# A change to a kernel

A Trainium2 kernel in raw Bass for eight cores. Each change is traced through the code before it is run; then its result is given, and at the end why.

## The inputs

From the reference program:

~~~python
D_MODEL = 1024
BATCH = 8
SEQ = 4096
DEPTH = 1
CHUNK = 64
SUB = 16
N_SUB = CHUNK // SUB
HG_DK = 128
HG_HEADS = D_MODEL // HG_DK
HG_DV = D_MODEL // HG_HEADS
HG_WIDTH = HG_HEADS * HG_DK
HG_VWIDTH = HG_HEADS * HG_DV
CONV_WIDTH = D_MODEL
CONV_TAPS = 31
FFN_HIDDEN = -(-8 * D_MODEL // (3 * 256)) * 256
DEEPNORM_ALPHA = (2 * DEPTH) ** 0.25
DEEPNORM_BETA = (8 * DEPTH) ** -0.25
LN_EPS = 1e-5
IN_WIDTH = 2 * HG_WIDTH + 2 * HG_VWIDTH + 2 * CONV_WIDTH + 2 * D_MODEL
IN_SPLITS = [HG_WIDTH,
             2 * HG_WIDTH,
             2 * HG_WIDTH + HG_VWIDTH,
             2 * HG_WIDTH + 2 * HG_VWIDTH,
             2 * HG_WIDTH + 2 * HG_VWIDTH + CONV_WIDTH,
             2 * HG_WIDTH + 2 * HG_VWIDTH + 2 * CONV_WIDTH,
             2 * HG_WIDTH + 2 * HG_VWIDTH + 2 * CONV_WIDTH + D_MODEL]
kernel_name = "hgrn2_conformer_conv_gated_hybrid"
def setup_inputs(seed: int = 0) -> dict:
    key = jax.random.key(seed)
    ks = jax.random.split(key, 20)
    f32 = jnp.float32
    def nrm(k, shape, scale):
        return jax.random.normal(k, shape, f32) * scale
    return {
        "x": jax.random.normal(ks[0], (BATCH, SEQ, D_MODEL), f32),
        "w_in": nrm(ks[1], (DEPTH, D_MODEL, IN_WIDTH), D_MODEL ** -0.5),
        "lb_param": nrm(ks[2], (DEPTH + 1, HG_WIDTH), 0.1),
        "hg_norm_g": 1.0 + nrm(ks[3], (DEPTH, HG_DV), 0.01),
        "w_hg_out": nrm(ks[4], (DEPTH, HG_VWIDTH, D_MODEL), HG_VWIDTH ** -0.5),
        "conv_w": nrm(ks[5], (DEPTH, CONV_TAPS, CONV_WIDTH), CONV_TAPS ** -0.5),
        "conv_b": nrm(ks[6], (DEPTH, CONV_WIDTH), 0.01),
        "conv_ln_g": 1.0 + nrm(ks[7], (DEPTH, CONV_WIDTH), 0.01),
        "conv_ln_b": nrm(ks[8], (DEPTH, CONV_WIDTH), 0.01),
        "w_conv_out": nrm(ks[9], (DEPTH, CONV_WIDTH, D_MODEL), CONV_WIDTH ** -0.5),
        "w_out": nrm(ks[10], (DEPTH, D_MODEL, D_MODEL), D_MODEL ** -0.5 * DEEPNORM_BETA),
        "ln1_g": 1.0 + nrm(ks[11], (DEPTH, D_MODEL), 0.01),
        "ln1_b": nrm(ks[12], (DEPTH, D_MODEL), 0.01),
        "w_ffn_in": nrm(ks[13], (DEPTH, D_MODEL, 2 * FFN_HIDDEN), D_MODEL ** -0.5),
        "w_ffn_out": nrm(ks[14], (DEPTH, FFN_HIDDEN, D_MODEL), FFN_HIDDEN ** -0.5 * DEEPNORM_BETA),
        "ln2_g": 1.0 + nrm(ks[15], (DEPTH, D_MODEL), 0.01),
        "ln2_b": nrm(ks[16], (DEPTH, D_MODEL), 0.01),
    }
~~~

## The kernel

This version passes the check below.

~~~python
import numpy as np
from contextlib import ExitStack
import concourse.bass as bass
import concourse.mybir as mybir
from concourse.bass_utils import run_bass_kernel_spmd
F32 = mybir.dt.float32
BF16 = mybir.dt.bfloat16
AF = mybir.ActivationFunctionType
ALU = mybir.AluOpType
D = 1024
NH = 8
FFN = 2816
NJJ = FFN // 128
TAPS = 31
IN_W = 8192
ALPHA = 2.0 ** 0.25
LN_EPS = 1e-5
RMS_EPS = LN_EPS * 128.0
N_CORES = 8
SEQ = 4096
TS = 512
NST = SEQ // TS
GRAN = 256
ACT_SETS = {AF.Tanh: "A", AF.Silu: "A", AF.Ln: "B", AF.Exp: "B", AF.Sigmoid: "C"}
XLAT = 0.40
ACT_PEN = 2.6
DMA_RATE = 220000.0
class Prog:
    ENGS = ("pe", "act", "dve", "pool", "sp")
    SAME_SYNC = ("act", "dve", "pool")
    def __init__(self):
        self.ops = []
        self.lastw = {}
        self.readers = {}
        self.dsem_count = {}
        self.dsem_last = {}
        self.epoch = 0
    def add(self, eng, fn, reads=(), writes=(), dsem=None, dur=0.3, lat=0.0, tbl=None, nbytes=0, after=()):
        i = len(self.ops)
        deps = set(after)
        for r in reads:
            w = self.lastw.get(r)
            if w is not None:
                deps.add(w)
        for w_ in writes:
            lw = self.lastw.get(w_)
            if lw is not None:
                deps.add(lw)
            deps.update(self.readers.get(w_, ()))
        for r in reads:
            self.readers.setdefault(r, []).append(i)
        for w_ in writes:
            self.lastw[w_] = i
            self.readers[w_] = []
        deps.discard(i)
        op = dict(eng=eng, fn=fn, deps=deps, dsem=dsem, sig=False, dval=None, ep=self.epoch,
                  dur=dur, lat=lat, tbl=tbl, nbytes=nbytes)
        if dsem is not None:
            if dsem in self.dsem_last:
                deps.add(self.dsem_last[dsem])
            self.dsem_last[dsem] = i
            self.dsem_count[dsem] = self.dsem_count.get(dsem, 0) + 16
            op["dval"] = self.dsem_count[dsem]
        self.ops.append(op)
        return i
    def list_schedule(self):
        ops = self.ops
        n = len(ops)
        body = [i for i in range(n) if ops[i]["fn"] is not None]
        tailops = [i for i in range(n) if ops[i]["fn"] is None]
        succ = [[] for _ in range(n)]
        indeg = [0] * n
        for i in body:
            for d in ops[i]["deps"]:
                succ[d].append(i)
                indeg[i] += 1
        blev = [0.0] * n
        for i in reversed(body):
            m = 0.0
            for j in succ[i]:
                if blev[j] > m:
                    m = blev[j]
            op = ops[i]
            blev[i] = m + op["dur"] + op["lat"] + op["nbytes"] / DMA_RATE
        ready_t = [0.0] * n
        finish = [0.0] * n
        eng_free = {e: 0.0 for e in self.ENGS}
        dma_free = 0.0
        cur_tbl = None
        ready = {e: [] for e in self.ENGS}
        for i in body:
            if indeg[i] == 0:
                ready[ops[i]["eng"]].append(i)
        order = []
        left = len(body)
        while left:
            best = None
            for e in self.ENGS:
                lst = ready[e]
                if not lst:
                    continue
                t_e = max(eng_free[e], min([ready_t[i] for i in lst]))
                if best is None or t_e < best[0]:
                    best = (t_e, e)
            t_e, e = best
            lst = ready[e]
            cands = [i for i in lst if ready_t[i] <= t_e + 1e-9]
            if e == "act":
                i = max(cands, key=lambda q: (blev[q] - (ACT_PEN if (ops[q]["tbl"] not in (None, cur_tbl)) else 0.0), -q))
            else:
                i = max(cands, key=lambda q: (blev[q], -q))
            lst.remove(i)
            op = ops[i]
            dur = op["dur"]
            if e == "act" and op["tbl"] is not None and op["tbl"] != cur_tbl:
                dur += 1.3
                cur_tbl = op["tbl"]
            eng_free[e] = t_e + dur
            if op["dsem"] is not None:
                dma_free = max(dma_free, t_e + dur) + op["nbytes"] / DMA_RATE
                finish[i] = dma_free + op["lat"]
            else:
                finish[i] = t_e + dur + op["lat"]
            order.append(i)
            left -= 1
            for j in succ[i]:
                indeg[j] -= 1
                lat = 0.0 if ops[j]["eng"] == e and op["dsem"] is None else XLAT
                if finish[i] + lat > ready_t[j]:
                    ready_t[j] = finish[i] + lat
                if indeg[j] == 0:
                    ready[ops[j]["eng"]].append(j)
        order += tailops
        remap = {old: new for new, old in enumerate(order)}
        newops = [ops[i] for i in order]
        for op in newops:
            op["deps"] = {remap[d] for d in op["deps"]}
        self.ops = newops
        self.est_makespan = max(finish) if finish else 0.0
    def finalize(self):
        ops = self.ops
        for op in ops:
            keep = set()
            latest = {}
            for d in op["deps"]:
                dop = ops[d]
                if dop["dsem"] is not None:
                    keep.add(d)
                elif dop["eng"] != op["eng"] or op["eng"] in self.SAME_SYNC:
                    if d > latest.get(dop["eng"], -1):
                        latest[dop["eng"]] = d
            for d in latest.values():
                ops[d]["sig"] = True
                keep.add(d)
            op["deps"] = keep
        cnt = {}
        for op in ops:
            if op["dsem"] is None and op["sig"]:
                k = (op["eng"], op["ep"])
                cnt[k] = cnt.get(k, 0) + 1
                op["sval"] = cnt[k]
        self.max_sval = max(cnt.values()) if cnt else 0
        waited = {e: {} for e in self.ENGS}
        for op in ops:
            need = {}
            for d in op["deps"]:
                dop = ops[d]
                if dop["dsem"] is not None:
                    key, val = ("d", dop["dsem"]), dop["dval"]
                else:
                    key, val = ("e", (dop["eng"], dop["ep"])), dop["sval"]
                if val > need.get(key, 0):
                    need[key] = val
            w = waited[op["eng"]]
            waits = []
            for key, val in need.items():
                if val > w.get(key, 0):
                    w[key] = val
                    waits.append((key, val))
            op["waits"] = waits
    def emit(self, block, esems, dsems):
        handles = {"pe": block.tensor, "act": block.scalar, "dve": block.vector,
                   "pool": block.gpsimd, "sp": block.sync}
        for ename in self.ENGS:
            myops = [op for op in self.ops if op["eng"] == ename]
            if not myops:
                continue
            def body(eng, myops=myops, ename=ename):
                for op in myops:
                    for (kind, k), val in op["waits"]:
                        eng.wait_ge(dsems[k] if kind == "d" else esems[k], val)
                    if op["fn"] is None:
                        continue
                    inst = op["fn"](eng)
                    if op["dsem"] is not None:
                        inst.then_inc(dsems[op["dsem"]], 16)
                    elif op["sig"]:
                        inst.then_inc(esems[(ename, op["ep"])], 1)
            handles[ename](body)
class V:
    def __init__(self, ap, k):
        self.ap = ap
        self.k = k
    def r(self, pat, **kw):
        return V(self.ap.rearrange(pat, **kw), self.k)
    def bc(self, axis, shape):
        return V(self.ap.unsqueeze(axis).broadcast_to(shape), self.k)
class Tl:
    def __init__(self, nc, name, base, off, shape, dt):
        assert off % GRAN == 0
        self.esz = 4 if dt == F32 else 2
        n = 1
        for s in shape:
            n *= s
        self.bytes = n * self.esz
        self.off = off
        self.h = nc.alloc_sbuf_tensor_at("sb_" + name, [128] + list(shape), dt, offset=base + off)
        self.idx = np.arange(n).reshape(shape)
        self.cache = {}
    def __getitem__(self, sl):
        if not isinstance(sl, tuple):
            sl = (sl,)
        tag = str(sl)
        if tag not in self.cache:
            e = (self.off + self.idx[sl].ravel() * self.esz) // GRAN
            self.cache[tag] = [("m", int(g)) for g in np.unique(e)]
        return V(self.h[(slice(None),) + sl], self.cache[tag])
    def all(self):
        return self[tuple(slice(None) for _ in self.idx.shape)]
def fsz(ap):
    n = 1
    for d in ap.shape[1:]:
        n *= d
    return n
NPP = 64
NCST = 128 + 4 + TS
def build_nc():
    nc = bass.Bass("TRN2", target_bir_lowering=False)
    def din(name, shape):
        return nc.dram_tensor(name, shape, F32, kind="ExternalInput").ap()
    x_d = din("x", [SEQ, D])
    xt_d = din("xt", [NST, 128, 8 * TS])
    w1_d = din("w1", [NH, 6, 128, 1024])
    tp_d = din("tp", [8, 4, 128, 2048])
    wm_d = din("wm", [8, 128, 4 * 1024])
    wo_d = din("w_out", [D, D])
    f1_d = din("wf1", [NJJ, 128, 2048])
    f2_d = din("w_ffn_out", [FFN, D])
    pp_d = din("pp", [128, NPP])
    lnp_d = din("lnp", [128, 4, D])
    cst_d = din("cst", [128, NCST])
    out_d = nc.dram_tensor("out", [SEQ, D], F32, kind="ExternalOutput").ap()
    yD = nc.dram_tensor("yD", [8, 128, SEQ], F32, kind="Internal").ap()
    onD = nc.dram_tensor("onD", [128, NH, SEQ], BF16, kind="Internal").ap()
    mxD = nc.dram_tensor("mxD", [NST, 128, 8, TS], BF16, kind="Internal").ap()
    f1D = nc.dram_tensor("f1D", [NJJ, 128, 2048], BF16, kind="Internal").ap()
    P = Prog()
    es = ExitStack()
    with es:
        base = (nc.sbuf_base + 255) // 256 * 256
        room = nc.sbuf_usable_end - base
        K = 1024
        def tile(name, off, shape, dt):
            t = Tl(nc, name, base, int(off), shape, dt)
            assert t.off + t.bytes <= room, (name, t.off + t.bytes, room)
            return t
        class Bump:
            def __init__(self, at, end):
                self.at, self.end = int(at), int(end)
            def __call__(self, name, shape, dt):
                t = tile(name, self.at, shape, dt)
                self.at += (t.bytes + GRAN - 1) // GRAN * GRAN
                assert self.at <= self.end, (name, self.at, self.end)
                return t
        top = room // GRAN * GRAN
        c = Bump(0, 7 * K)
        identB = c("identB", [128], BF16)
        ones128 = c("ones128", [128], BF16)
        ones1024 = c("ones1024", [128], BF16)
        cst = c("cst", [NCST], F32)
        pp = c("pp", [NPP], F32)
        lbt = c("lbt", [4, NH], F32)
        st6 = [c(f"st{i}", [12], F32) for i in range(2)]
        mvs = [c(f"mv{i}", [2], F32) for i in range(2)]
        lgs = [c(f"lg{i}", [1], F32) for i in range(2)]
        rss = [c(f"rs{i}", [1], F32) for i in range(2)]
        mask = cst[0:128]
        e_rms = cst[128:129]
        e_ln = cst[129:130]
        e_ln4 = cst[130:131]
        scanmask = cst[132:132 + TS]
        xT = tile("xT", 7 * K, [NST, 8, TS], BF16)
        b = Bump(71 * K, top)
        NW = 10
        Wr = [b(f"W{i}", [8, 128], BF16) for i in range(NW)]
        Tp = [b(f"Tp{i}", [8, 2, 128], BF16) for i in range(4)]
        U2 = b("U2", [32, 129], BF16)
        Y2 = b("Y2", [32, 128], F32)
        YT = [b(f"YT{i}", [1024], F32) for i in range(4)]
        conv_end = b.at
        F = [[b(f"F{i}_{p}", [TS], F32) for i in range(4)] for p in range(2)]
        Qp = [b(f"Qp{p}", [4, 128], BF16) for p in range(2)]
        Qx = [b(f"Qx{p}", [4, 64], BF16) for p in range(2)]
        Kb = [b(f"Kb{p}", [4, 192], BF16) for p in range(2)]
        K2 = [b(f"Kc{p}", [4, 128], BF16) for p in range(2)]
        og = [b(f"og{p}", [TS], BF16) for p in range(2)]
        vt = [b(f"vt{p}", [4, 128], BF16) for p in range(2)]
        Kt = [b(f"Kt{p}", [4, 128], BF16) for p in range(2)]
        Tb = [b(f"Tb{p}", [4, 128], BF16) for p in range(2)]
        Eb = [b(f"Eb{p}", [4], F32) for p in range(2)]
        Am = [b(f"Am{p}", [4, 128], BF16) for p in range(2)]
        osq = [b(f"osq{p}", [TS], BF16) for p in range(2)]
        rso = [b(f"rso{p}", [TS], F32) for p in range(2)]
        onb = [b(f"onb{p}", [TS], BF16) for p in range(4)]
        sgl = [b(f"sgl{p}", [TS], F32) for p in range(2)]
        ub = [b(f"ub{p}", [TS], BF16) for p in range(2)]
        NY = 11
        b2 = Bump(Tp[0].off, conv_end)
        yr = [b2(f"y{i}", [TS], F32) for i in range(NY)]
        cbf = [b2(f"cbf{i}", [TS], BF16) for i in range(2)]
        csq = [b2(f"csq{i}", [TS], BF16) for i in range(2)]
        cmean = b2("cmean", [TS], F32)
        cvar = b2("cvar", [TS], F32)
        cmsq = b2("cmsq", [TS], F32)
        un = [b2(f"un{i}", [8, TS], BF16) for i in range(2)]
        on = b2("on", [8, TS], BF16)
        wj = [tile(f"wj{i}", 71 * K + i * 8 * K, [4, 8, 128], BF16) for i in range(2)]
        b2 = Bump(conv_end, top)
        wj += [b2(f"wj{i}", [4, 8, 128], BF16) for i in range(2, 8)]
        mix = [b2(f"mix{i}", [TS], BF16) for i in range(4)]
        sab = [[b2(f"sab{i}_{q}", [TS], F32) for q in range(2)] for i in range(2)]
        wout = tile("wout", 7 * K, [8, D], BF16)
        wf2 = tile("wf2", 23 * K, [NJJ, D], BF16)
        lnt = tile("lnt", 71 * K, [4, D], F32)
        R = [tile(f"R{i}", Tp[0].off + i * 4 * K, [D], F32) for i in range(4)]
        mxi = [tile(f"mxi{i}", Tp[0].off + 16 * K + i * 8 * K, [8, TS], BF16) for i in range(2)]
        NF = 6
        f1r = [tile(f"f1r{i}", Tp[0].off + 32 * K + i * 4 * K, [2, 8, 128], BF16) for i in range(NF)]
        b3 = Bump(conv_end, top)
        actb = b3("actb", [NJJ, TS], BF16)
        hT = [b3(f"hT{i}", [8, TS], BF16) for i in range(2)]
        R += [b3(f"R{i}", [D], F32) for i in range(4, 8)]
        hb = [b3(f"hb{i}", [D], BF16) for i in range(2)]
        sg3 = [tile(f"sg{i}", 67 * K + i * 2 * K, [TS], F32) for i in range(2)]
        sg3 += [tile(f"sg{i}", 83 * K + i * 2 * K, [TS], F32) for i in range(2, 4)]
        psb = [es.enter_context(nc.psum_tensor(f"psb{i}", [128, 512], F32)) for i in range(8)]
        NEP = 8
        esems = {(e, ep): es.enter_context(nc.semaphore(f"s_{e}_{ep}"))
                 for e in ("pe", "act", "dve", "pool") for ep in range(NEP)}
        block = es.enter_context(nc.Block())
        def ks(*vs):
            out = []
            for v in vs:
                out += v.k
            return out
        def mm(out, lhsT, rhs, start, stop):
            o, l, r = out.ap, lhsT.ap, rhs.ap
            return P.add("pe", lambda e: e.matmul(o, lhsT=l, rhs=r, start=start, stop=stop), ks(lhsT, rhs), out.k,
                         dur=max(60, fsz(r)) / 2400.0 + 0.003, lat=0.15)
        def tr(out, in_):
            o, i, d = out.ap, in_.ap, identB.all().ap
            P.add("pe", lambda e: e.transpose(o, i, d), ks(in_, identB.all()), out.k, dur=0.06, lat=0.15)
        def act(out, in_, func, scale=None, bias=None):
            kw = {}
            rd = list(in_.k)
            ptr = 0
            for nm, v in (("scale", scale), ("bias", bias)):
                if v is None:
                    continue
                if isinstance(v, V):
                    kw[nm] = v.ap
                    rd += v.k
                    ptr += 1
                else:
                    kw[nm] = v
            o, i = out.ap, in_.ap
            return P.add("act", lambda e: e.activation(out=o, in_=i, func=func, **kw), rd, out.k,
                         dur=0.19 + fsz(o) / 1200.0 + 0.09 * ptr, tbl=ACT_SETS.get(func))
        def edur(eng, n, rate):
            return 0.16 + n / 960.0 / rate if eng == "dve" else 0.2 + n * 2.2 / 1200.0
        def tt(out, a, b_, op, eng="dve", rate=1.0):
            o, x, y = out.ap, a.ap, b_.ap
            return P.add(eng, lambda e: e.tensor_tensor(out=o, in0=x, in1=y, op=op), ks(a, b_), out.k,
                         dur=edur(eng, fsz(o), rate))
        def ts(out, a, s1, s2, op0, op1, eng="dve", rate=1.4):
            rd = list(a.k)
            sc = []
            for s in (s1, s2):
                if isinstance(s, V):
                    rd += s.k
                    sc.append(s.ap)
                else:
                    sc.append(s)
            o, x = out.ap, a.ap
            return P.add(eng, lambda e: e.tensor_scalar(out=o, in0=x, scalar1=sc[0], scalar2=sc[1], op0=op0, op1=op1),
                         rd, out.k, dur=(edur(eng, fsz(o), rate) if eng == "dve" else 0.2 + fsz(o) * 1.2 / 1200.0))
        def stt(out, a, s, b_, op0, op1):
            rd = ks(a, b_)
            if isinstance(s, V):
                rd += s.k
                sv = s.ap
            else:
                sv = s
            o, x, y = out.ap, a.ap, b_.ap
            return P.add("dve", lambda e: e.scalar_tensor_tensor(out=o, in0=x, scalar=sv, in1=y, op0=op0, op1=op1),
                         rd, out.k, dur=0.19 + fsz(o) / 960.0)
        def cp(out, in_, eng="dve", rate=1.0):
            if eng == "act":
                return act(out, in_, AF.Copy)
            o, i = out.ap, in_.ap
            return P.add(eng, lambda e: e.tensor_copy(out=o, in_=i), in_.k, out.k,
                         dur=(edur(eng, fsz(o), rate) if eng == "dve" else 0.2 + fsz(o) * 1.2 / 1200.0))
        def memset(out, val, eng="dve"):
            o = out.ap
            return P.add(eng, lambda e: e.memset(o, val), [], out.k, dur=0.1 + fsz(o) / 960.0)
        def vtr(out, in_):
            o, i = out.ap, in_.ap
            return P.add("dve", lambda e: e.transpose(out=o, in_=i), in_.k, out.k, dur=0.16 + fsz(o) / 960.0)
        dnames = []
        def dma(eng, out, in_, reads, writes, dsem, nbytes, after=()):
            if dsem not in dnames:
                dnames.append(dsem)
            return P.add(eng, lambda e: e.dma_start(out=out, in_=in_), reads, writes, dsem=dsem,
                         dur=(0.9 if eng == "pool" else 0.08), lat=2.0, nbytes=nbytes, after=after)
        def load(t, src, dsem, nbytes, cast=False, reads=(), after=()):
            return dma("pool" if cast else "sp", t.ap, src, list(reads), t.k, dsem, nbytes, after)
        ps_free = list(range(8))
        def newps():
            assert ps_free, "out of PSUM banks"
            i = ps_free.pop(0)
            return i
        def relps(*ids):
            for i in ids:
                assert i not in ps_free
                ps_free.append(i)
        def pv(i, a=0, z=512):
            return V(psb[i][:, a:z], [("ps", i)])
        def pv3(i, n):
            return V(psb[i][:].rearrange("p (a b) -> p a b", a=n), [("ps", i)])
        ctr = {}
        def ring(lst, name):
            i = ctr.get(name, 0)
            ctr[name] = i + 1
            return lst[i % len(lst)], i % len(lst)
        load(cst.all(), cst_d, "c0", 128 * NCST * 4)
        load(pp.all(), pp_d, "c1", 128 * NPP * 4)
        def wload(h, q):
            t, i = ring(Wr, "W")
            load(t.all(), w1_d[h, q].rearrange("p (k n) -> p k n", k=8), f"w{i}", 128 * 4096, cast=True)
            return t
        Wh = {}
        def xload(t, pieces):
            n = 8 // pieces
            for i in range(pieces):
                src = xt_d[t].rearrange("p (k n) -> p k n", k=8)[:, i * n:(i + 1) * n, :]
                load(xT[t, i * n:(i + 1) * n, :], src, f"x{t}_{i}", 128 * n * TS * 4, cast=True)
        Wh[("h", 0)] = [wload(0, 0)]
        xload(0, 4)
        Wh[("h", 0)] += [wload(0, q) for q in (1, 2, 3)]
        Wh[("g", 0)] = [wload(0, q) for q in (4, 5)]
        for t in range(1, NST):
            xload(t, 1)
        one = sgl[0]
        memset(one[0:128], 1.0 / 128.0)
        cp(ones128.all(), one[0:128])
        memset(one[128:256], 1.0 / 1024.0)
        cp(ones1024.all(), one[128:256])
        idf = sgl[1]
        memset(idf.all(), 0.0)
        memset(U2[:, 0:1], 0.0)
        memset(Tb[0][0, :], 0.0)
        from_cst = V(cst.h[:, 0:128], cst[0:128].k)
        up = one[256:384]
        cp(up, from_cst)
        tt(idf[1:128], V(cst.h[:, 1:128], mask.k), V(cst.h[:, 0:127], mask.k), ALU.subtract)
        cp(idf[0:1], V(cst.h[:, 0:1], mask.k))
        cp(identB.all(), idf[0:128])
        lb0, lb1 = pp[0:8], pp[8:16]
        gn = pp[16:17]
        tt(lbt[3, :], lb0, lb1, ALU.subtract)
        act(lbt[0, :], lbt[3, :], AF.Sigmoid)
        ts(lbt[1, :], lbt[0, :], -0.5, 0.5, ALU.mult, ALU.add)
        ts(lbt[2, :], lbt[0, :], 0.5, -0.5, ALU.mult, ALU.add)
        ts(lbt[3, :], lbt[0, :], 0.5, 0.5, ALU.mult, ALU.add)
        def cbv(j):
            return pp[24 + j:25 + j]
        def cgv(j):
            return pp[32 + j:33 + j]
        def cbbv(j):
            return pp[40 + j:41 + j]
        last_pe = [0]
        def front(s):
            h, t = divmod(s, 8)
            p = s % 2
            if t == 0 and ("h", h) not in Wh:
                Wh[("h", h)] = [wload(h, q) for q in range(4)]
            wq, wf, wo, wi = Wh[("h", h)]
            F0, F1, F2, F3 = F[p]
            for (w, dst, fn) in ((wf, F1, AF.Tanh), (wq, F0, AF.Silu), (wo, og[p], AF.Silu)):
                ps = newps()
                for kc in range(8):
                    last_pe[0] = mm(pv(ps), w[kc, :], xT[t, kc, :], kc == 0, kc == 7)
                    if kc == 3:
                        yield
                act(dst.all(), pv(ps), fn, scale=(0.5 if fn == AF.Tanh else None))
                relps(ps)
                yield
                if fn == AF.Tanh:
                    act(F2.all(), F1.all(), AF.Ln, scale=lbt[1, h:h + 1], bias=lbt[3, h:h + 1])
                    ts(F3.all(), F1.all(), lbt[2, h:h + 1], lbt[1, h:h + 1], ALU.mult, ALU.add, eng="pool")
                    o, m, i2 = F1.all().ap, scanmask.ap, F2.all().ap
                    P.add("dve", lambda e, o=o, m=m, i2=i2: e.tensor_tensor_scan(
                        out=o, data0=m, data1=i2, initial=0.0, op0=ALU.mult, op1=ALU.add),
                        ks(scanmask, F2.all()), F1.all().k, dur=1.2)
            ps = newps()
            for tl in range(4):
                for kc in range(8):
                    mm(pv(ps, tl * 128, tl * 128 + 128), xT[t, kc, tl * 128:tl * 128 + 128], wi[kc, :],
                       kc == 0, kc == 7)
                if tl % 2 == 1:
                    yield
            cp(vt[p].all(), pv3(ps, 4))
            relps(ps)
            act(F2.all(), F1.all(), AF.Exp)
            yield
            f2v = V(F2.h[:].rearrange("p (b q) -> p b q", b=4), F2.all().k)
            e1 = V(f2v.ap[:, :, 63], F2.all().k)
            e2 = V(f2v.ap[:, :, 127], F2.all().k)
            tt(Qp[p].all(), V(F0.h[:].rearrange("p (b q) -> p b q", b=4), F0.all().k), f2v, ALU.mult)
            tt(Eb[p].all(), e1, e2, ALU.mult, eng="pool")
            tt(Qx[p].all(), Qp[p][:, 64:128], e1.bc(2, [128, 4, 64]), ALU.mult)
            act(F0.all(), F1.all(), AF.Exp, scale=-1.0)
            yield
            kv = Kb[p]
            kout = V(kv.h[:].rearrange("p b (s q) -> p b s q", s=3)[:, :, 0:3:2, :], kv.all().k)
            tt(kout, V(F3.h[:].rearrange("p (b s q) -> p b s q", b=4, s=2), F3.all().k),
               V(F0.h[:].rearrange("p (b s q) -> p b s q", b=4, s=2), F0.all().k), ALU.mult)
            yield
            tt(kv[:, 64:128], kv[:, 0:64], e1.bc(2, [128, 4, 64]), ALU.mult, eng="pool")
            tt(K2[p].all(), kv[:, 64:192], e2.bc(2, [128, 4, 128]), ALU.mult, eng="pool")
            yield
        def back(s):
            h, t = divmod(s, 8)
            p = s % 2
            ps = newps()
            psv = V(psb[ps][:].bitcast(BF16), [("ps", ps)])
            for bb in range(4):
                tr(V(psv.ap[:, bb * 128:bb * 128 + 128], psv.k), K2[p][bb, :])
            cp(Kt[p].all(), V(psv.ap[:, 0:512].rearrange("p (a b) -> p a b", a=4), psv.k), eng="act")
            relps(ps)
            yield
            psA = newps()
            for bb in range(4):
                for hf in range(2):
                    c0 = bb * 128 + hf * 64
                    mm(pv(psA, c0, c0 + 64), Kb[p][bb, hf * 64:hf * 64 + 128], Qp[p][bb, hf * 64:hf * 64 + 64], True, True)
            tt(Am[p].all(), pv3(psA, 4), mask.bc(1, [128, 4, 128]), ALU.mult)
            relps(psA)
            yield
            psK = newps()
            for bb in range(4):
                mm(pv(psK, bb * 128, bb * 128 + 128), Kt[p][bb, :], vt[p][bb, :], True, True)
            yield
            for bb in range(4):
                if bb == 3 and t == 7:
                    if s < 63:
                        memset(Tb[1 - p][0, :], 0.0)
                    continue
                dst = Tb[p][bb + 1, :] if bb < 3 else Tb[1 - p][0, :]
                stt(dst, Tb[p][bb, :], Eb[p][bb:bb + 1], pv(psK, bb * 128, bb * 128 + 128), ALU.mult, ALU.add)
                if bb % 2 == 1:
                    yield
            relps(psK)
            yield
            psO = newps()
            for bb in range(4):
                c0 = bb * 128
                mm(pv(psO, c0, c0 + 128), vt[p][bb, :], Am[p][bb, :], True, False)
                mm(pv(psO, c0, c0 + 64), Tb[p][bb, :], Qp[p][bb, 0:64], False, False)
                mm(pv(psO, c0 + 64, c0 + 128), Tb[p][bb, :], Qx[p][bb, :], False, True)
            act(osq[p].all(), pv(psO), AF.Square)
            yield
            psM = newps()
            mm(pv(psM), ones128.all(), osq[p].all(), True, True)
            act(rso[p].all(), pv(psM), AF.Ln, bias=e_rms)
            relps(psM)
            yield
            act(rso[p].all(), rso[p].all(), AF.Exp, scale=-0.5)
            tt(rso[p].all(), rso[p].all(), og[p].all(), ALU.mult, eng="pool")
            yield
            ob, oi = ring(onb, "onb")
            stt(ob.all(), pv(psO), gn, rso[p].all(), ALU.mult, ALU.mult)
            relps(psO)
            dma("sp", onD[:, h, t * TS:(t + 1) * TS], ob.all().ap, ob.all().k, [("onD", t, h)], f"on{oi}", 128 * TS * 2)
            yield
        tpq = {}
        def glu(k):
            j, t = divmod(k, 8)
            if t == 0 and ("g", j) not in Wh:
                Wh[("g", j)] = [wload(j, 4), wload(j, 5)]
            if t == 5:
                tpq[j] = []
                for q in range(4):
                    tl, i = ring(Tp, "Tp")
                    load(tl.all(), tp_d[j, q].rearrange("p (c s n) -> p c s n", c=8, s=2), f"tp{i}", 128 * 8192, cast=True)
                    tpq[j].append(tl)
            wv, wg = Wh[("g", j)]
            pG, pV = newps(), newps()
            for (ps, w) in ((pG, wg), (pV, wv)):
                for kc in range(8):
                    mm(pv(ps), w[kc, :], xT[t, kc, :], kc == 0, kc == 7)
                    if kc % 4 == 3:
                        yield
            sg, _ = ring(sgl, "sgl")
            act(sg.all(), pv(pG), AF.Tanh, scale=0.5)
            u, _ = ring(ub, "ub")
            stt(u.all(), sg.all(), 1.0, pv(pV), ALU.add, ALU.mult)
            relps(pG, pV)
            yield
            vtr(U2[:, 1 + 16 * t:17 + 16 * t].r("p c q -> p q c"), u.all())
            yield
        def conv(j):
            for c4 in range(8):
                ps = newps()
                tpt = tpq[j][c4 // 2]
                for i in range(4):
                    cc = c4 * 4 + i
                    ci = cc % 8
                    mm(pv(ps, i * 128, i * 128 + 128), tpt[ci, 0, :], U2[cc, 1:129], True, False)
                    mm(pv(ps, i * 128, i * 128 + 128), tpt[ci, 1, :], U2[cc, 0:128], False, True)
                act(Y2[c4 * 4:c4 * 4 + 4, :], pv3(ps, 4), AF.Copy, scale=0.5)
                relps(ps)
                yield
            for q4 in range(4):
                yt, yi = ring(YT, "YT")
                vtr(yt.all(), Y2[:, q4 * 32:q4 * 32 + 32].r("p c q -> p q c"))
                dma("sp", yD[j][:, q4 * 1024:q4 * 1024 + 1024], yt.all().ap, yt.all().k,
                    [("yD", j, 2 * q4), ("yD", j, 2 * q4 + 1)], f"yt{yi}", 128 * 4096)
                yield
        def merged(gens):
            gens = list(gens)
            while gens:
                for g in list(gens):
                    try:
                        next(g)
                    except StopIteration:
                        gens.remove(g)
                        continue
                    yield
        def run(gens):
            for _ in merged(gens):
                pass
        def chain(*gens):
            for g in gens:
                yield from g
        def cast_f1(i, after):
            dma("pool", f1D[i], f1_d[i], [], [("f1D", i)], f"cf{i % 4}", 128 * 12288, after=[after])
        def lnconv(t):
            ys = []
            for j in range(8):
                yt, i = ring(yr, "yr")
                load(yt.all(), yD[j][:, t * TS:(t + 1) * TS], f"y{i}", 128 * TS * 4, reads=[("yD", j, t)])
                ys.append(yt)
            yield
            p1, p2 = newps(), newps()
            for j in range(8):
                cb_, _ = ring(cbf, "cbf")
                cs_, _ = ring(csq, "csq")
                ts(cb_.all(), ys[j].all(), cbv(j), None, ALU.add, ALU.bypass)
                act(cs_.all(), ys[j].all(), AF.Square, bias=cbv(j))
                mm(pv(p1), ones1024.all(), cb_.all(), j == 0, j == 7)
                mm(pv(p2), ones1024.all(), cs_.all(), j == 0, j == 7)
                yield
            cp(cmean.all(), pv(p1), eng="act")
            act(cmsq.all(), pv(p1), AF.Square)
            relps(p1)
            tt(cvar.all(), pv(p2), cmsq.all(), ALU.subtract)
            relps(p2)
            act(cvar.all(), cvar.all(), AF.Ln, bias=e_ln)
            act(cvar.all(), cvar.all(), AF.Exp, scale=-0.5)
            yield
            for j in range(8):
                stt(ys[j].all(), ys[j].all(), cbv(j), cmean.all(), ALU.add, ALU.subtract)
                tt(ys[j].all(), ys[j].all(), cvar.all(), ALU.mult)
                act(un[t % 2][j, :], ys[j].all(), AF.Silu, scale=cgv(j), bias=cbbv(j))
                yield
        def wmload(j):
            load(wj[j].all(), wm_d[j].rearrange("p (s k n) -> p s k n", s=4, k=8), f"wm{j}", 128 * 16384, cast=True)
        def onload(t):
            load(on.all(), onD[:, :, t * TS:(t + 1) * TS], "onl", 128 * 8192, reads=[("onD", t, h) for h in range(8)])
        def merge_tile(t):
            for j in range(8):
                pa, pb, pgb, pga = newps(), newps(), newps(), newps()
                srcs = [(pga, 0, lambda kc: xT[t, kc, :]), (pgb, 1, lambda kc: xT[t, kc, :]),
                        (pb, 2, lambda kc: un[t % 2][kc, :]), (pa, 3, lambda kc: on[kc, :])]
                if j == 7:
                    srcs = [srcs[3], srcs[2], srcs[0], srcs[1]]
                for (ps, si, src) in srcs:
                    for kc in range(8):
                        mm(pv(ps), wj[j][si, kc, :], src(kc), kc == 0, kc == 7)
                    yield
                (sa, sb_), _ = ring(sab, "sab")
                act(sa.all(), pv(pga), AF.Tanh, scale=0.5)
                act(sb_.all(), pv(pgb), AF.Tanh, scale=0.5)
                stt(sb_.all(), sb_.all(), 1.0, pv(pb), ALU.add, ALU.mult)
                stt(sa.all(), sa.all(), 1.0, pv(pa), ALU.add, ALU.mult)
                relps(pga, pgb, pb, pa)
                m, i = ring(mix, "mix")
                tt(m.all(), sa.all(), sb_.all(), ALU.add)
                dma("sp", mxD[t][:, j, :], m.all().ap, m.all().k, [("mxD", t, j)], f"mx{i}", 128 * 1024)
                yield
        P.epoch = 0
        run([front(0)])
        gk = 0
        convs = []
        ncast = 0
        for s in range(64):
            P.epoch = min(3, s // 16)
            gens = [back(s)]
            if s + 1 < 64:
                gens.append(front(s + 1))
            want = min(64, (s + 1) * 64 // 55)
            gg = []
            while gk < want:
                gg.append(glu(gk))
                gk += 1
                if gk % 8 == 0:
                    gg.append(conv(gk // 8 - 1))
            if gg:
                gens.append(chain(*gg))
            if s == 57:
                gens.append(lnconv(0))
            if s >= 8 and s % 2 == 0 and ncast < NJJ:
                cast_f1(ncast, last_pe[0])
                ncast += 1
            run(gens)
            if s == 62:
                wmload(0)
                wmload(1)
        while ncast < NJJ:
            cast_f1(ncast, last_pe[0])
            ncast += 1
        onload(0)
        for j in range(2, 8):
            wmload(j)
        for t in range(NST):
            P.epoch = 4 if t < 4 else 5
            gens = [merge_tile(t)]
            if t + 1 < NST:
                gens.append(lnconv(t + 1))
            if t == 2:
                load(wout.all(), wo_d.rearrange("(k p) n -> p k n", p=128), "wo", 128 * 32768, cast=True)
            if t >= 3:
                a, z = 4 * t - 12, 4 * t - 8
                load(wf2[a:z, :], f2_d[a * 128:z * 128, :].rearrange("(k p) n -> p k n", p=128), f"f2_{t}",
                     128 * 4096 * (z - a), cast=True)
            run(gens)
            if t + 1 < NST:
                onload(t + 1)
        load(lnt.all(), lnp_d, "lnt", 128 * 16384)
        load(wf2[20:22, :], f2_d[20 * 128:22 * 128, :].rearrange("(k p) n -> p k n", p=128), "f2_8", 128 * 8192, cast=True)
        f1q = []
        def f1load(t, jj):
            tl, i = ring(f1r, "f1r")
            load(tl.all(), f1D[jj].rearrange("p (s k n) -> p s k n", s=2, k=8), f"f1_{i}", 128 * 4096, reads=[("f1D", jj)])
            return tl
        def rload(t):
            for tb in range(4):
                i = (t % 2) * 4 + tb
                load(R[i].all(), x_d[t * TS + tb * 128:t * TS + tb * 128 + 128, :], f"r{i}", 128 * 4096)
        def mxload(t):
            load(mxi[t % 2].all(), mxD[t], f"mi{t % 2}", 128 * 8192, reads=[("mxD", t, j) for j in range(8)])
        def lnorm(r, gi, eps, hbt=None):
            q = ctr.get("ln", 0)
            ctr["ln"] = q + 1
            q %= 2
            s6, mv, lg, rs = st6[q], mvs[q], lgs[q], rss[q]
            for hf in range(2):
                o, i = s6[hf * 6:hf * 6 + 6], r[hf * 512:hf * 512 + 512]
                P.add("dve", lambda e, o=o.ap, i=i.ap: e.bn_stats(out=o, in_=i), i.k, o.k, dur=0.68)
            P.add("dve", lambda e, o=mv.all().ap, i=s6.all().ap: e.bn_aggr(out=o, in_=i), s6.all().k, mv.all().k, dur=0.2)
            act(lg.all(), mv[1:2], AF.Ln, bias=eps)
            act(rs.all(), lg.all(), AF.Exp, scale=-0.5)
            yield
            ts(r.all(), r.all(), mv[0:1], rs.all(), ALU.subtract, ALU.mult)
            tt(r.all(), r.all(), lnt[gi, :], ALU.mult)
            tt(r.all(), r.all(), lnt[gi + 1, :], ALU.add)
            if hbt is not None:
                cp(hbt.all(), r.all(), eng="act")
            yield
        def pre(t):
            rload(t)
            mxload(t)
            yield
            for tb in range(4):
                r = R[(t % 2) * 4 + tb]
                for hf in range(2):
                    ps = newps()
                    for kc in range(8):
                        mm(pv(ps), mxi[t % 2][kc, tb * 128:tb * 128 + 128], wout[kc, hf * 512:hf * 512 + 512],
                           kc == 0, kc == 7)
                    rv = r[hf * 512:hf * 512 + 512]
                    stt(rv, rv, 2.0 * ALPHA, pv(ps), ALU.mult, ALU.add)
                    relps(ps)
                    yield
                h_, _ = ring(hb, "hb")
                yield from lnorm(r, 0, e_ln4, h_)
                ps = newps()
                psv = V(psb[ps][:].bitcast(BF16), [("ps", ps)])
                for kc in range(8):
                    tr(V(psv.ap[:, kc * 128:kc * 128 + 128], psv.k), h_[kc * 128:kc * 128 + 128])
                cp(hT[t % 2][:, tb * 128:tb * 128 + 128], V(psv.ap.rearrange("p (a b) -> p a b", a=8), psv.k),
                   eng=("act" if tb % 2 else "dve"))
                relps(ps)
                yield
        def ffn1(t):
            for jj in range(NJJ):
                w = f1load(t, jj)
                pg, pu = newps(), newps()
                for (ps, si) in ((pg, 0), (pu, 1)):
                    for kc in range(8):
                        mm(pv(ps), w[si, kc, :], hT[t % 2][kc, :], kc == 0, kc == 7)
                sg, _ = ring(sg3, "sg3")
                act(sg.all(), pv(pg), AF.Silu)
                tt(actb[jj, :], sg.all(), pv(pu), ALU.mult)
                relps(pg, pu)
                yield
        def ffn2(t):
            for tb in range(4):
                i = (t % 2) * 4 + tb
                r = R[i]
                for hf in range(2):
                    ps = newps()
                    for kc in range(NJJ):
                        mm(pv(ps), actb[kc, tb * 128:tb * 128 + 128], wf2[kc, hf * 512:hf * 512 + 512],
                           kc == 0, kc == NJJ - 1)
                        if kc % 8 == 7:
                            yield
                    rv = r[hf * 512:hf * 512 + 512]
                    stt(rv, rv, ALPHA, pv(ps), ALU.mult, ALU.add)
                    relps(ps)
                    yield
                yield from lnorm(r, 2, e_ln)
                row = t * TS + tb * 128
                dma("sp", out_d[row:row + 128, :], r.all().ap, r.all().k, [], f"o{i}", 128 * 4096)
        P.epoch = 6
        run([pre(0)])
        for t in range(NST):
            P.epoch = 6 if t < 4 else 7
            gens = [chain(ffn1(t), ffn2(t))]
            if t + 1 < NST:
                gens.append(pre(t + 1))
            run(gens)
        dsems = {d: es.enter_context(nc.semaphore("d_" + d)) for d in dnames}
        P.add("sp", None)
        fin = P.ops[-1]
        P.list_schedule()
        P.finalize()
        print("list schedule: estimated makespan %.0f us, %d ops, max count %d, %d dma semaphores" % (
            P.est_makespan, len(P.ops), P.max_sval, len(dnames)))
        fin["waits"] = [(("d", f"o{i}"), P.dsem_count[f"o{i}"]) for i in range(8)]
        P.emit(block, esems, dsems)
    return nc
def make_consts():
    cst = np.zeros((128, NCST), np.float32)
    p = np.arange(128)[:, None]
    t = np.arange(128)[None, :]
    cst[:, 0:128] = (p <= t).astype(np.float32)
    cst[:, 128] = RMS_EPS
    cst[:, 129] = LN_EPS
    cst[:, 130] = 4.0 * LN_EPS
    m = np.ones(TS, np.float32)
    m[::64] = 0.0
    cst[:, 132:132 + TS] = m
    return cst
def pack_params(lb_param, hg_norm_g, conv_b, conv_ln_g, conv_ln_b):
    pp = np.zeros((128, NPP), np.float32)
    pp[:, 0:16] = lb_param.reshape(2, NH, 128).transpose(2, 0, 1).reshape(128, 16)
    pp[:, 16] = hg_norm_g.reshape(128)
    pp[:, 24:32] = conv_b.reshape(8, 128).T
    pp[:, 32:40] = conv_ln_g.reshape(8, 128).T
    pp[:, 40:48] = conv_ln_b.reshape(8, 128).T
    return pp
def toeplitz(conv_w):
    m = np.zeros((1024, 2, 32, 32), np.float32)
    for r in range(32):
        for q in range(32):
            if 0 <= q - r <= 30:
                m[:, 0, r, q] = conv_w[30 - (q - r)]
            if 0 <= q - r + 32 <= 30:
                m[:, 1, r, q] = conv_w[30 - (q - r + 32)]
    m = m.reshape(8, 4, 32, 2, 32, 32)
    out = np.zeros((8, 4, 32, 32, 2, 4, 32), np.float32)
    for g in range(4):
        out[:, g, :, :, :, g, :] = m[:, g].transpose(0, 3, 1, 2, 4)
    out = out.reshape(8, 128, 4, 8 * 2 * 128).transpose(0, 2, 1, 3)
    return np.ascontiguousarray(out)
def blocks(w):
    n = w.shape[1] // 128
    return np.ascontiguousarray(w.reshape(8, 128, n, 128).transpose(2, 1, 0, 3)).reshape(n, 128, 1024)
def make_in_maps(x, w_in, lb_param, hg_norm_g, w_hg_out, conv_w, conv_b, conv_ln_g, conv_ln_b,
                 w_conv_out, w_out, ln1_g, ln1_b, w_ffn_in, w_ffn_out, ln2_g, ln2_b):
    f = lambda a: np.ascontiguousarray(np.asarray(a, dtype=np.float32))
    lnp = np.ascontiguousarray(np.broadcast_to(
        np.stack([f(ln1_g)[0], f(ln1_b)[0], f(ln2_g)[0], f(ln2_b)[0]])[None], (128, 4, D)))
    wb = blocks(f(w_in)[0]).reshape(8, 8, 128, 1024)
    w1 = np.ascontiguousarray(np.stack([wb[0], wb[1], wb[3], wb[2], wb[4], wb[5]], axis=1))
    w1 = w1[:, [0, 1, 2, 3, 4, 5]]
    wm = np.stack([wb[6], wb[7], blocks(f(w_conv_out)[0]), blocks(f(w_hg_out)[0])], axis=2)
    wm = np.ascontiguousarray(wm).reshape(8, 128, 4096)
    fb = blocks(f(w_ffn_in)[0])
    wf1 = np.ascontiguousarray(np.stack([fb[:NJJ], fb[NJJ:]], axis=2)).reshape(NJJ, 128, 2048)
    shared = {
        "w1": w1, "tp": toeplitz(f(conv_w)[0]), "wm": wm, "w_out": f(w_out)[0], "wf1": wf1,
        "w_ffn_out": f(w_ffn_out)[0],
        "pp": pack_params(f(lb_param), f(hg_norm_g)[0], f(conv_b)[0], f(conv_ln_g)[0], f(conv_ln_b)[0]),
        "lnp": lnp, "cst": make_consts(),
    }
    xs = f(x)
    maps = []
    for i in range(xs.shape[0]):
        xt = xs[i].T.reshape(8, 128, NST, TS).transpose(2, 1, 0, 3)
        maps.append(dict(shared, x=xs[i], xt=np.ascontiguousarray(xt).reshape(NST, 128, 8 * TS)))
    return maps
def kernel(**inputs):
    in_maps = make_in_maps(**inputs)
    nc = build_nc()
    res = run_bass_kernel_spmd(nc, in_maps, core_ids=list(range(N_CORES)))
    return np.stack([np.asarray(r["out"], dtype=np.float32) for r in res.results], axis=0)
~~~

## The check

Each version is built for the chip and then run in the instruction-level simulator with its race detector on. The run must end, and the outputs must be finite and agree with the reference within bounds. A version can fail by a data race, a semaphore race, a deadlock, NaN or inf, wrong values, a read of memory that it has not written, or a refusal by the build. The simulator fills memory that was never written with NaN and refuses most reads of bytes that still belong to an earlier tile.

## Change 1, to the kernel above

~~~diff
--- before.py
+++ after.py
@@ -24,6 +24,7 @@
 ACT_SETS = {AF.Tanh: "A", AF.Silu: "A", AF.Ln: "B", AF.Exp: "B", AF.Sigmoid: "C"}
 XLAT = 0.40
 ACT_PEN = 2.6
+ACT_HOLD = 0.0
 DMA_RATE = 220000.0
 class Prog:
     ENGS = ("pe", "act", "dve", "pool", "sp")
@@ -99,13 +100,19 @@
                 lst = ready[e]
                 if not lst:
                     continue
-                t_e = max(eng_free[e], min([ready_t[i] for i in lst]))
+                if e == "act":
+                    t_e = max(eng_free[e], min([ready_t[i] + (
+                        ACT_HOLD if ops[i]["tbl"] not in (None, cur_tbl) else 0.0) for i in lst]))
+                else:
+                    t_e = max(eng_free[e], min([ready_t[i] for i in lst]))
                 if best is None or t_e < best[0]:
                     best = (t_e, e)
             t_e, e = best
             lst = ready[e]
             cands = [i for i in lst if ready_t[i] <= t_e + 1e-9]
             if e == "act":
+                now = [i for i in cands if ops[i]["tbl"] in (None, cur_tbl)]
+                cands = now or cands
                 i = max(cands, key=lambda q: (blev[q] - (ACT_PEN if (ops[q]["tbl"] not in (None, cur_tbl)) else 0.0), -q))
             else:
                 i = max(cands, key=lambda q: (blev[q], -q))
@@ -294,7 +301,7 @@
         NW = 10
         Wr = [b(f"W{i}", [8, 128], BF16) for i in range(NW)]
         Tp = [b(f"Tp{i}", [8, 2, 128], BF16) for i in range(4)]
-        U2 = b("U2", [32, 129], BF16)
+        U2 = b("U2", [129, 32], BF16)
         Y2 = b("Y2", [32, 128], F32)
         YT = [b(f"YT{i}", [1024], F32) for i in range(4)]
         conv_end = b.at
@@ -311,6 +318,7 @@
         Am = [b(f"Am{p}", [4, 128], BF16) for p in range(2)]
         osq = [b(f"osq{p}", [TS], BF16) for p in range(2)]
         rso = [b(f"rso{p}", [TS], F32) for p in range(2)]
+        oo = [b(f"oo{p}", [TS], F32) for p in range(2)]
         onb = [b(f"onb{p}", [TS], BF16) for p in range(4)]
         sgl = [b(f"sgl{p}", [TS], F32) for p in range(2)]
         ub = [b(f"ub{p}", [TS], BF16) for p in range(2)]
@@ -394,7 +402,7 @@
             o, x = out.ap, a.ap
             return P.add(eng, lambda e: e.tensor_scalar(out=o, in0=x, scalar1=sc[0], scalar2=sc[1], op0=op0, op1=op1),
                          rd, out.k, dur=(edur(eng, fsz(o), rate) if eng == "dve" else 0.2 + fsz(o) * 1.2 / 1200.0))
-        def stt(out, a, s, b_, op0, op1):
+        def stt(out, a, s, b_, op0, op1, after=()):
             rd = ks(a, b_)
             if isinstance(s, V):
                 rd += s.k
@@ -403,7 +411,7 @@
                 sv = s
             o, x, y = out.ap, a.ap, b_.ap
             return P.add("dve", lambda e: e.scalar_tensor_tensor(out=o, in0=x, scalar=sv, in1=y, op0=op0, op1=op1),
-                         rd, out.k, dur=0.19 + fsz(o) / 960.0)
+                         rd, out.k, dur=0.19 + fsz(o) / 960.0, after=after)
         def cp(out, in_, eng="dve", rate=1.0):
             if eng == "act":
                 return act(out, in_, AF.Copy)
@@ -467,7 +475,7 @@
         cp(ones1024.all(), one[128:256])
         idf = sgl[1]
         memset(idf.all(), 0.0)
-        memset(U2[:, 0:1], 0.0)
+        memset(U2[0, :], 0.0)
         memset(Tb[0][0, :], 0.0)
         from_cst = V(cst.h[:, 0:128], cst[0:128].k)
         up = one[256:384]
@@ -506,12 +514,12 @@
                 relps(ps)
                 yield
                 if fn == AF.Tanh:
-                    act(F2.all(), F1.all(), AF.Ln, scale=lbt[1, h:h + 1], bias=lbt[3, h:h + 1])
+                    ts(F2.all(), F1.all(), lbt[1, h:h + 1], lbt[3, h:h + 1], ALU.mult, ALU.add, eng="pool")
                     ts(F3.all(), F1.all(), lbt[2, h:h + 1], lbt[1, h:h + 1], ALU.mult, ALU.add, eng="pool")
                     o, m, i2 = F1.all().ap, scanmask.ap, F2.all().ap
                     P.add("dve", lambda e, o=o, m=m, i2=i2: e.tensor_tensor_scan(
-                        out=o, data0=m, data1=i2, initial=0.0, op0=ALU.mult, op1=ALU.add),
-                        ks(scanmask, F2.all()), F1.all().k, dur=1.2)
+                        out=o, data0=m, data1=i2, initial=1.0, op0=ALU.max, op1=ALU.mult),
+                        ks(scanmask, F2.all()), F1.all().k, dur=1.3)
             ps = newps()
             for tl in range(4):
                 for kc in range(8):
@@ -521,20 +529,20 @@
                     yield
             cp(vt[p].all(), pv3(ps, 4))
             relps(ps)
-            act(F2.all(), F1.all(), AF.Exp)
-            yield
-            f2v = V(F2.h[:].rearrange("p (b q) -> p b q", b=4), F2.all().k)
-            e1 = V(f2v.ap[:, :, 63], F2.all().k)
-            e2 = V(f2v.ap[:, :, 127], F2.all().k)
+            act(F2.all(), F1.all(), AF.Ln)
+            yield
+            f2v = V(F1.h[:].rearrange("p (b q) -> p b q", b=4), F1.all().k)
+            e1 = V(f2v.ap[:, :, 63], F1.all().k)
+            e2 = V(f2v.ap[:, :, 127], F1.all().k)
             tt(Qp[p].all(), V(F0.h[:].rearrange("p (b q) -> p b q", b=4), F0.all().k), f2v, ALU.mult)
             tt(Eb[p].all(), e1, e2, ALU.mult, eng="pool")
             tt(Qx[p].all(), Qp[p][:, 64:128], e1.bc(2, [128, 4, 64]), ALU.mult)
-            act(F0.all(), F1.all(), AF.Exp, scale=-1.0)
+            act(F2.all(), F2.all(), AF.Exp, scale=-1.0)
             yield
             kv = Kb[p]
             kout = V(kv.h[:].rearrange("p b (s q) -> p b s q", s=3)[:, :, 0:3:2, :], kv.all().k)
             tt(kout, V(F3.h[:].rearrange("p (b s q) -> p b s q", b=4, s=2), F3.all().k),
-               V(F0.h[:].rearrange("p (b s q) -> p b s q", b=4, s=2), F0.all().k), ALU.mult)
+               V(F2.h[:].rearrange("p (b s q) -> p b s q", b=4, s=2), F2.all().k), ALU.mult)
             yield
             tt(kv[:, 64:128], kv[:, 0:64], e1.bc(2, [128, 4, 64]), ALU.mult, eng="pool")
             tt(K2[p].all(), kv[:, 64:192], e2.bc(2, [128, 4, 128]), ALU.mult, eng="pool")
@@ -578,7 +586,9 @@
                 mm(pv(psO, c0, c0 + 128), vt[p][bb, :], Am[p][bb, :], True, False)
                 mm(pv(psO, c0, c0 + 64), Tb[p][bb, :], Qp[p][bb, 0:64], False, False)
                 mm(pv(psO, c0 + 64, c0 + 128), Tb[p][bb, :], Qx[p][bb, :], False, True)
-            act(osq[p].all(), pv(psO), AF.Square)
+            sq = act(osq[p].all(), pv(psO), AF.Square)
+            stt(oo[p].all(), pv(psO), gn, og[p].all(), ALU.mult, ALU.mult, after=[sq])
+            relps(psO)
             yield
             psM = newps()
             mm(pv(psM), ones128.all(), osq[p].all(), True, True)
@@ -586,11 +596,9 @@
             relps(psM)
             yield
             act(rso[p].all(), rso[p].all(), AF.Exp, scale=-0.5)
-            tt(rso[p].all(), rso[p].all(), og[p].all(), ALU.mult, eng="pool")
             yield
             ob, oi = ring(onb, "onb")
-            stt(ob.all(), pv(psO), gn, rso[p].all(), ALU.mult, ALU.mult)
-            relps(psO)
+            tt(ob.all(), oo[p].all(), rso[p].all(), ALU.mult, eng="pool")
             dma("sp", onD[:, h, t * TS:(t + 1) * TS], ob.all().ap, ob.all().k, [("onD", t, h)], f"on{oi}", 128 * TS * 2)
             yield
         tpq = {}
@@ -617,7 +625,7 @@
             stt(u.all(), sg.all(), 1.0, pv(pV), ALU.add, ALU.mult)
             relps(pG, pV)
             yield
-            vtr(U2[:, 1 + 16 * t:17 + 16 * t].r("p c q -> p q c"), u.all())
+            vtr(U2[1 + 16 * t:17 + 16 * t, :].r("p q c -> p (q c)"), u.all())
             yield
         def conv(j):
             for c4 in range(8):
@@ -626,8 +634,8 @@
                 for i in range(4):
                     cc = c4 * 4 + i
                     ci = cc % 8
-                    mm(pv(ps, i * 128, i * 128 + 128), tpt[ci, 0, :], U2[cc, 1:129], True, False)
-                    mm(pv(ps, i * 128, i * 128 + 128), tpt[ci, 1, :], U2[cc, 0:128], False, True)
+                    mm(pv(ps, i * 128, i * 128 + 128), tpt[ci, 0, :], U2[1:129, cc], True, False)
+                    mm(pv(ps, i * 128, i * 128 + 128), tpt[ci, 1, :], U2[0:128, cc], False, True)
                 act(Y2[c4 * 4:c4 * 4 + 4, :], pv3(ps, 4), AF.Copy, scale=0.5)
                 relps(ps)
                 yield
@@ -869,8 +877,8 @@
     cst[:, 128] = RMS_EPS
     cst[:, 129] = LN_EPS
     cst[:, 130] = 4.0 * LN_EPS
-    m = np.ones(TS, np.float32)
-    m[::64] = 0.0
+    m = np.zeros(TS, np.float32)
+    m[::64] = 1.0
     cst[:, 132:132 + TS] = m
     return cst
 def pack_params(lb_param, hg_norm_g, conv_b, conv_ln_g, conv_ln_b):
~~~

### Trace

1. Hunks in order.
- `ACT_HOLD = 0.0` and the `list_schedule` edits: ScalarE prefers ops of the current table; order only.
- `U2` goes from `[32, 129]` to `[129, 32]` bf16, 8256 bytes both ways.
- New `oo[0..1]`, `[TS]` fp32, 2 KiB each, in bump `b`.
- `stt` gains `after`.
- The zero memset moves to `U2[0, :]`.
- `front`: F2 = f on pool; the scan becomes max/mult with initial 1.0; F2 = Ln(F1), then Exp(-F2); `f2v`, `e1`, `e2` read F1; `kout` reads F2.
- `back`: a new `stt` reads `psO` into `oo[p]` after `sq`; `relps(psO)` comes earlier; the final product is on pool.
- `glu`: the `vtr` output is `U2[1+16t:17+16t, :]`.
- `conv`: moving operands `U2[1:129, cc]`, `U2[0:128, cc]`.
- The scan mask is inverted.

2. Scheduler. With `ACT_HOLD` 0, `t_e` is as before and `cands` is non-empty; `now or cands` keeps it so. An op enters `ready` only at `indeg[j] == 0`, so `order` stays topological. `finalize` computes `sval` and waits from that order, and each engine emits its subsequence. No cycle can form. Ops on one DMA semaphore are chained by `deps.add(self.dsem_last[dsem])`. `after` enters through `deps = set(after)` and is remapped with the rest.

3. Space. Per partition from 71 KiB: Wr 20, Tp 16, U2 8.25, Y2 16, YT 16, so `conv_end` = 147.25 KiB. After it: F 16, Qp 2, Qx 1, Kb 3, K2 2, og 2, vt 2, Kt 2, Tb 2, Eb 0.5, Am 2, osq 2, rso 4, oo 4, onb 4, sgl 4, ub 2 = 54.5, ending at 201.75 KiB. The unchanged later bump holds 6×8 + 4 + 8 = 60 KiB from the same `conv_end`, ending at 207.25 KiB under the same `top`. The new total lies 5.5 KiB below that and fits. Aliasing of `oo` with `wj` is tracked by `("m", granule)` keys on absolute offsets, so `wmload` waits for the last `oo` readers.

4. Scan meaning. The old form, state·mask + log f with mask 0 at chunk starts, shows the scan as `(data0 op0 state) op1 data1`. New: max(m, state)·f. f = `lbt[1]`·tanh + `lbt[3]` = lb + (1−lb)·sigmoid, inside (0,1]. Column 0: max(1, 1)·f0. Column 1: max(0, f0)·f1. Column 64: state ≤ 1, so max(1, state) = 1 and the product restarts. Column 448 is the last restart. F1 equals the old Exp(cumsum(ln f)). `scanmask = cst[132:132+TS]` has no other reader.

5. Can the product reach zero and give Ln = −inf? lb is a sigmoid of a difference with spread about 0.14, so near 0.5; four sigma gives about 0.36. A typical f is about 0.75, and 0.75^64 is about 1e-8. Even f = lb = 0.36 for all 64 steps gives 4e-29, a normal fp32 number, with reciprocal 2.5e28. Ln and Exp(−·) stay finite. The Trainium skill, ScalarE: Activation LUTs, states that the tables cover each function's natural fp32 domain. The old code evaluated Exp at the same argument, −cumsum.

6. Hazards on F0–F3. Tanh writes F1. Pool writes F2 and F3 from F1. The scan lists reads `ks(scanmask, F2.all())` and write `F1.all().k`, so it waits on the F2 writer and, through `self.readers`, on both pool readers. `act(F2, F1, Ln)` waits on the scan (RAW F1, WAR F2). `act(F2, F2, Exp)` follows on act, which is in `SAME_SYNC`. `kout` carries `F2.all().k`; `e1` and `e2` carry `F1.all().k`, so the Tanh of `front(s+2)` waits for the pool ops `Eb`, `kv[:, 64:128]`, `K2`. F0 keeps Silu(q) and is written before `Qp` reads it. All pool operands are SBUF.

7. `psO` readers. Does the DVE read collide with the ScalarE read of the same bank? The Trainium skill, PSUM — Partial Sum Buffer, counts read against read on one bank as a collision. `after=[sq]` closes it: `act` returns the op index, `finalize` takes the latest act dependency, marks it `sig`, and DVE waits on that completion. The `stt` has one PSUM tensor, a pointer scalar `gn`, and SBUF `og[p]`: legal.

8. Earlier `relps(psO)`. Both readers are recorded under `("ps", psO)` before the release, so the next matmul there depends on both. Inside the group, `start=True` per `bb` block precedes that block's two accumulating matmuls, in add order through the shared key, unchanged. Banks are held for less time, so `assert ps_free` is eased. The generator keeps the same number of yields.

9. `oo` and `ob`. oo = psO·gn·og, ob = oo·rstd, the same product as before. `oo[p]` is written before each read; `back(s+2)` rewrites it after the pool read by WAR keys. `og[p]` is read in `back(s)`, added before `front(s+2)`, which runs in step s+1. The pool op writes bf16 `ob` in SBUF; the DMA waits on `ob.all().k`. For s = 0, 4, 63 the ring slots are 0, 0, 3, each guarded by the WAR on the previous DMA's semaphore.

10. `U2` layout. Old: stream element i = q·32 + c landed at `U2[c, 1+16t+q]`. New: a flat run of 512 from row 1+16t puts i at row 1+16t+q, column c. The mapping is the same. t=0 writes rows 1–16, t=7 rows 113–128; the memset covers row 0. All 129 rows are written before `conv(0)`. The output `[128, 512]` now matches the input shape.

11. Keys of `U2`. Granules hold 128 elements, four rows. `U2[1:129, cc]` touches granules 0–32 and `U2[0:128, cc]` granules 0–31. The writes cover bytes 64+1024t to 1087+1024t, granules 4t to 4t+4. So each conv matmul waits on all eight transposes and the memset. `glu(8j+8)` follows `conv(j)` in the chain, and its `vtr` waits on the latest PE reader of those granules. Matmuls complete in program order per the Trainium skill, TensorE: Matmul & The Clock Gate, so one wait suffices.

12. Strided moving operand. The operand is partition dim 0 plus one dim of step 32, count 128; `fsz` gives 128. For cc = 31 the last element is 128·32+31 = 4127 < 4128, inside the row. The step is far below the 16-bit field, and starts are 2-byte aligned. The builder's own checks on a strided `rhs`, on integer indexing of the last dim, and on the max/mult scan pair are not printed.

13. Weighing. No fault follows from the printed lines. The riskiest new access is the DVE read of `psO` beside the ScalarE Square, closed by `after=[sq]`. Next comes the in-place reuse of F1/F2, closed by granule keys. A residual risk is a builder refusal of the scan ops or the strided operand. The version is expected to pass.

Verdict before the run: it passes the check (chance of passing: 82 in 100).

### Result

The version passed the check. It also gave the right result on a Trainium2 chip.

## Why change 1 passed

A near version failed with a data race:

~~~text
PsumBankConflict: PSUM bank conflict (core 0): DVE READ(psb4) and the earlier Activation READ(psb4) both use PSUM bank 4, partitions 0-31, and nothing orders them: the earlier instruction is Activation instruction #14 and engine DVE is only synchronized with Activation instructions through #11.
Prior Instruction I-16263 : ACT Activation out=[dt.bfloat16@sb_osq0_106_set:[[512, 128], [1, 512]]] in=[dt.float32@psb4_set:[[512, 128], [1, 512]], 0, 1, 0] func=ActivationFunctionType.Square  update:S[s_act_0]++1
[cut]
~~~

From that version to this one:

~~~diff
--- before.py
+++ after.py
@@ -403,5 +403,5 @@
             return P.add(eng, lambda e: e.tensor_scalar(out=o, in0=x, scalar1=sc[0], scalar2=sc[1], op0=op0, op1=op1),
                          rd, out.k, dur=(edur(eng, fsz(o), rate) if eng == "dve" else 0.2 + fsz(o) * 1.2 / 1200.0))
-        def stt(out, a, s, b_, op0, op1):
+        def stt(out, a, s, b_, op0, op1, after=()):
             rd = ks(a, b_)
             if isinstance(s, V):
@@ -412,5 +412,5 @@
             o, x, y = out.ap, a.ap, b_.ap
             return P.add("dve", lambda e: e.scalar_tensor_tensor(out=o, in0=x, scalar=sv, in1=y, op0=op0, op1=op1),
-                         rd, out.k, dur=0.19 + fsz(o) / 960.0)
+                         rd, out.k, dur=0.19 + fsz(o) / 960.0, after=after)
         def cp(out, in_, eng="dve", rate=1.0):
             if eng == "act":
@@ -587,6 +587,6 @@
                 mm(pv(psO, c0, c0 + 64), Tb[p][bb, :], Qp[p][bb, 0:64], False, False)
                 mm(pv(psO, c0 + 64, c0 + 128), Tb[p][bb, :], Qx[p][bb, :], False, True)
-            act(osq[p].all(), pv(psO), AF.Square)
-            stt(oo[p].all(), pv(psO), gn, og[p].all(), ALU.mult, ALU.mult)
+            sq = act(osq[p].all(), pv(psO), AF.Square)
+            stt(oo[p].all(), pv(psO), gn, og[p].all(), ALU.mult, ALU.mult, after=[sq])
             relps(psO)
             yield
~~~

The riskiest new access is in `back`: `stt(oo[p].all(), pv(psO), gn, og[p].all(), ...)` now follows `act(osq[p].all(), pv(psO), AF.Square)` directly, so VectorE and ScalarE read one PSUM bank. From the read and write keys, `Prog.add` builds dependencies only through `lastw` and, for writes, `readers`; two reads of `("ps", psO)` get no edge unless `after` names one. The Trainium skill, PSUM — Partial Sum Buffer, states that two engines on one bank × quadrant collide, reads against reads included. The message applies the same rule.

The near version lacked the edge. Its message names the Activation Square writing `sb_osq0_106_set` from `psb4_set` and an unordered DVE read of bank 4, synchronized only through Activation #11 while the Square is #14. The printed part of the message does not show the DVE instruction, but this `stt` is the only VectorE read of `psO` in `back` and the only op to which the repair adds an edge.

Here `sq = act(...)` and `after=[sq]`, passed on by `after=after` in `stt`, put the Square into `deps`; `finalize` sets `sig` and DVE waits for its increment.

In the original kernel the same two reads were ordered indirectly: its `stt` read `rso[p]`, which descends from the Square through `osq[p]`, the `psM` matmul, Ln, Exp and the pool multiply. Moving the read ahead of that chain removed the protection. No chip run of the `stt` without the edge is shown; this version ran correctly on a chip.

The trace in hindsight. Step 7 decided it: it named the read-against-read bank collision on `psO` and closed it with `after=[sq]`, exactly the edge the near version lacked. No step's conclusion is false here; in step 9 the guard by a previous DMA does not apply at s = 0, where ring slot 0 has had no DMA yet and needs none. Step 12 left unprinted builder checks open on the strided `rhs`, the integer index of the last dim and the max/mult scan pair; the build and the chip run settle all three for this kernel. Step 4 inferred the scan's operand order from the old code, and step 5 estimated the product's range; the finite, correct outputs confirm both for these inputs. Step 3 leaned on the unprinted value of `top` through the unchanged 207.25 KiB bump; the build accepted it.

To carry over. When a change moves a PSUM read earlier under a tracker that orders only against writes, check whether another engine reads the same bank × quadrant and whether the old position was ordered only through a data chain that the read now runs ahead of; if nothing else orders the two reads, they need an order of their own, such as an explicit semaphore edge.
